# A change to a kernel

A Trainium2 kernel in raw Bass. Each change is traced through the code before it is run; then its result is given, and at the end why.

## The inputs

From the reference program:

~~~python
D_MODEL = 1024
BATCH = 1
SEQ = 512
DEPTH = 2
HEAD_DIM = 64
FOX_HEADS = 6
DIFF_HEADS = 4
DIFF_QK_DIM = 32
DIFF_V_DIM = 64
DSA_HEADS = 6
DSA_KV_DIM = 64
IDX_HEADS = 4
IDX_DIM = 64
DSA_TOPK = 256
ROPE_THETA = 500000.0
ROPE_FRACTION = 4
Q_BLOCK = 128
NORM_EPS = 1e-6
FFN_HIDDEN = -(-8 * D_MODEL // (3 * 256)) * 256
MIX_WIDTH = FOX_HEADS * HEAD_DIM + DIFF_HEADS * DIFF_V_DIM + DSA_HEADS * HEAD_DIM
SPLIT_SIZES = (
    FOX_HEADS * HEAD_DIM,
    FOX_HEADS * HEAD_DIM,
    FOX_HEADS * HEAD_DIM,
    FOX_HEADS,
    DIFF_HEADS * 2 * DIFF_QK_DIM,
    DIFF_HEADS * 2 * DIFF_QK_DIM,
    DIFF_HEADS * DIFF_V_DIM,
    DSA_HEADS * HEAD_DIM,
    DSA_KV_DIM,
    DSA_KV_DIM,
    IDX_HEADS * IDX_DIM,
    IDX_DIM,
    IDX_HEADS,
)
IN_WIDTH = sum(SPLIT_SIZES)
GRID_W = 64
CTX_LEN = 256
ROPE_THETA_2 = 10000.0
A_HEADS = 8
A_KV_HEADS = 2
A_WINDOW = 128
A_BLOCK = 128
B_HEADS = 8
B_Q_LORA = 384
B_KV_LORA = 256
B_NOPE = 64
B_ROPE = 32
B_V = 64
B_BLOCK = 128
def setup_inputs(seed=0):
    out = dict(first_inputs(seed))
    for name, value in second_inputs(seed + 1).items():
        if name != "x":
            out[name + "_2"] = value
    return out
def setup_inputs(seed=0):
    import zlib
    import numpy as np
    out = dict(_drawn_inputs(seed))
    spreads = {}
    factors = {'attn_norm': 4.018,
     'fox_qn': 8.0,
     'fox_kn': 8.0,
     'diff_qn': 8.0,
     'diff_kn': 8.0,
     'diff_lk1': 4.837,
     'diff_lq2': 2.741,
     'diff_subln': 8.0,
     'dsa_qn': 8.0,
     'dsa_kn': 8.0,
     'ffn_norm': 4.813,
     'ctx_2': 3.185,
     'ada_b_2': 8.0,
     'norm_g_2': 8.0,
     'a_sink_2': 8.0,
     'b_q_norm_g_2': 8.0,
     'b_w_uq_2': 5.306,
     'b_kv_norm_g_2': 8.0,
     'c_rpb_2': 8.0}
    for name, (base, spread) in spreads.items():
        noise = np.random.default_rng([zlib.crc32(name.encode()), seed]).standard_normal(out[name].shape)
        drawn = base * np.exp(spread * noise) if base else spread * noise
        out[name] = __import__('jax').numpy.asarray(drawn.astype(out[name].dtype))
    for name, factor in factors.items():
        out[name] = (out[name] * factor).astype(out[name].dtype)
    return out
~~~

## The kernel

This version passes the check below. Parts that the changes do not touch are left out, as marked.

~~~python
from contextlib import ExitStack
import numpy as np
import concourse.bass as bass
from concourse import mybir
F32 = mybir.dt.float32
F32R = mybir.dt.float32r
ALU = mybir.AluOpType
ACT = mybir.ActivationFunctionType
AX = mybir.AxisListType
ds = bass.ds
P = 128
DM = 1024
KD = DM // P
S = 512
# ... lines 15 to 22 left out
NA = NT + NC
# ... lines 24 to 49 left out
CONST_COLS = [("ident", 128), ("tri", 128), ("causal", 512), ("before", 128), ("colmask", 64),
# ... lines 51 to 59 left out
def shape_tables():
# ... lines 61 to 65 left out
    put("ident", i == j)
# ... lines 67 to 105 left out
class Chain:
    def __init__(self, sem):
        self.sem, self.n = sem, 1
    def step(self, ins):
        self.n = self.n + 1
        return ins.then_inc(self.sem, 1)
# ... lines 112 to 114 left out
def build_program(nc, I, consts, out):
    ctx = ExitStack()
    with ctx:
# ... lines 118 to 243 left out
        probs_t2, probs_t3 = ([at(f"probs_t{n}_{i}", [P, 2 * ALL], F32, base + 24576 + 6144 * i) for i in range(2)] for n, base in ((2, B1 + 19200), (3, R2)))
        probs2, probs3 = ([at(f"probs{n}_{i}", [P, 2 * ALL], F32, base + 36864 + 6144 * i) for i in range(2)] for n, base in ((2, B1 + 19200), (3, R2)))
# ... lines 246 to 268 left out
        ps = ctx.enter_context(nc.psum_tensor("ps", [P, 8, 512], F32))
        flat = ps[:].rearrange("p b c -> p (b c)")
# ... lines 271 to 280 left out
        sig = Signals()
        sig.x_loaded = semaphore("x_loaded")
        sig.x_half0 = semaphore("x_half0")
        sig.x_half1 = semaphore("x_half1")
        sig.consts = semaphore("consts")
        sig.pad_done = semaphore("pad_done")
        sig.pad_store = semaphore("pad_store")
        sig.out_stored = semaphore("out_stored")
        sig.out_scaled = semaphore("out_scaled")
        sig.w_high_done = semaphore("w_high_done")
        sig.w_low_done = semaphore("w_low_done")
        sig.w_used = semaphore("w_used")
        sig.bank_done = semaphore("bank_done")
        sig.evac_act = semaphore("evac_act")
        sig.evac_vec = semaphore("evac_vec")
        sig.sq_ready = semaphore("sq_ready")
        sig.sq_added = semaphore("sq_added")
        sig.ctx_copied = semaphore("ctx_copied")
        sig.gate_scaled = semaphore("gate_scaled")
        sig.silu_scaled = semaphore("silu_scaled")
        sig.sum_step = semaphore("sum_step")
        sig.root_ready = semaphore("root_ready")
        sig.inv_ready = semaphore("inv_ready")
        sig.full_ready = semaphore("full_ready")
        sig.part_high = semaphore("part_high")
        sig.part_low = semaphore("part_low")
        sig.ctx_part = semaphore("ctx_part")
        sig.staged_ready = semaphore("staged_ready")
        sig.qk_bank = semaphore("qk_bank")
        sig.qk_ready = semaphore("qk_ready")
        sig.scores_ready = semaphore("scores_ready")
        sig.max_ready = semaphore("max_ready")
        sig.probs_ready = semaphore("probs_ready")
        sig.probs_turned = semaphore("probs_turned")
        sig.turned_ready = semaphore("turned_ready")
        sig.turned_second = semaphore("turned_second")
        sig.sum_inverse = semaphore("sum_inverse")
        sig.o_ready = semaphore("o_ready")
        sig.o_done = semaphore("o_done")
        sig.eps_ready = semaphore("eps_ready")
        sig.parts_squared = semaphore("parts_squared")
        sig.parts_summed = semaphore("parts_summed")
        sig.parts_rooted = semaphore("parts_rooted")
        sig.parts_ready = semaphore("parts_ready")
        sig.gate_signed = semaphore("gate_signed")
        sig.gate_logs = semaphore("gate_logs")
        sig.gate_ready = semaphore("gate_ready")
        sig.gates_summed = semaphore("gates_summed")
        sig.gate_copied = semaphore("gate_copied")
        sig.gate_low = semaphore("gate_low")
        sig.idx_rotated = semaphore("idx_rotated")
        sig.z_store0 = semaphore("z_store0")
        sig.z_store1 = semaphore("z_store1")
        sig.z_load0 = semaphore("z_load0")
        sig.silu_ready = semaphore("silu_ready")
        sig.prod_ready = semaphore("prod_ready")
        sig.bias_load0 = semaphore("bias_load0")
        sig.bias_load1 = semaphore("bias_load1")
        sig.bias_masked = semaphore("bias_masked")
        sig.pool_prep = semaphore("pool_prep")
        sig.mod_ready = semaphore("mod_ready")
        sig.side_landed = semaphore("side_landed")
        sig.ada_landed0 = semaphore("ada_landed0")
        sig.ada_landed1 = semaphore("ada_landed1")
        sig.ada_half = semaphore("ada_half")
        sig.ada_added = semaphore("ada_added")
        sig.ada_done = semaphore("ada_done")
        sig.ada_taken = semaphore("ada_taken")
        sig.cond_ready = semaphore("cond_ready")
        sig.x_turned = semaphore("x_turned")
        sig.w_gated = semaphore("w_gated")
        sig.gate_stored = semaphore("gate_stored")
        sig.gate_landed = semaphore("gate_landed")
        sig.x_copied = semaphore("x_copied")
        sig.idx_staged = semaphore("idx_staged")
        sig.idx_turned = semaphore("idx_turned")
        sig.idx_copied = semaphore("idx_copied")
        sig.idx_scores = semaphore("idx_scores")
        sig.idx_relu = semaphore("idx_relu")
        sig.idx_used = semaphore("idx_used")
        sig.combined = semaphore("combined")
        sig.inverse_wide = semaphore("inverse_wide")
        sig.qk_high = semaphore("qk_high")
        sig.wide_ready = semaphore("wide_ready")
        sig.o_scaled = semaphore("o_scaled")
        sig.fold_ready = semaphore("fold_ready")
        sig.fold_taken = semaphore("fold_taken")
        sig.pair_squared = semaphore("pair_squared")
        sig.pair_summed = semaphore("pair_summed")
        sig.pair_rooted = semaphore("pair_rooted")
        sig.pair_inverse = semaphore("pair_inverse")
        sig.pair_wide = semaphore("pair_wide")
        sig.pair_done = semaphore("pair_done")
        sig.keep_ready = semaphore("keep_ready")
        sig.half_scored = semaphore("half_scored")
        sig.sink_ready = semaphore("sink_ready")
        sig.sink_exp = semaphore("sink_exp")
        sig.rope_staged = semaphore("rope_staged")
        sig.keys_staged = semaphore("keys_staged")
        sig.pair_staged = semaphore("pair_staged")
# ... lines 381 to 390 left out
        ident = cst("ident")
# ... lines 392 to 554 left out
        class Modulation:
# ... lines 556 to 563 left out
            def multiply(self, e, B, g, half, ch):
# ... lines 565 to 567 left out
                for k in range(4 * half, 4 * half + 4):
                    ch.wait(e)
                    for v in range(2):
                        acc, w, c = ada_acc[:, 2 * (g % 2) + v, :], ada_w[:, k, :], cond[:, k, v:v + 1]
                        if k == 0:
                            ins = e.tensor_scalar(acc, w, c, None, ALU.mult)
                        else:
                            ins = e.scalar_tensor_tensor(out=acc, in0=w, scalar=c, in1=acc, op0=ALU.mult, op1=ALU.add)
                        if k % 4 == 3 and v == 1:
                            ins.then_inc(sig.ada_added if half else sig.ada_half, 1)
                        else:
                            ch.step(ins)
# ... lines 580 to 597 left out
        class Part:
# ... lines 599 to 603 left out
            def table(self, base):
                return small[:, base:base + 140].rearrange("p (t g) -> p t g", t=NT)[:, :, self.at:self.at + self.heads]
        class InProduct(Product):
# ... lines 607 to 622 left out
            def columns(self, i):
                return sum(b - a for a, b in IN_GROUPS[i][1])
# ... lines 625 to 647 left out
            def turn_index(self, e, B, c):
# ... lines 649 to 654 left out
                for n, t in enumerate(range(1, NT) if c < 2 else range(NT)):
                    src = proj[:, t, IQ + 128 * c:IQ + 128 * c + 128] if c < 2 else idx_keys[:, t, :]
                    mm = e.transpose(ps[:, bank, n * P:(n + 1) * P], src, ident)
# ... lines 658 to 769 left out
            def prepare(self, e, B, L, ch):
# ... lines 771 to 774 left out
                ch.step(e.tensor_tensor(gate_sel[:].rearrange("p (h w) -> p h w", h=FH), bc(ident[0:70, 0:FH].unsqueeze(2), [70, FH, P]),
                                        bc(ident[0:70, 64:64 + FH].unsqueeze(2), [70, FH, P]), ALU.add))
# ... lines 777 to 813 left out
            def stage_index(self, e, B, ch):
                for c, heads in ((IQ, IH), (IK, 1)):
                    ins = self.turn(e, ch, proj[:, :, c:c + heads * 64].rearrange("p t (h w) -> p t h w", h=heads), heads, 64)
                    if c == IQ:
                        ins.then_inc(sig.idx_rotated, 1)
                        e.wait_ge(sig.idx_rotated, B["idx_rotated"] + 1)
                    else:
                        ch.step(ins)
# ... lines 822 to 829 left out
            def scale(self, e, B, ch, p):
# ... lines 831 to 837 left out
                for n, (name, c, heads) in enumerate(x.gains):
                    y = x.view(c, heads)
                    ins = e.tensor_tensor(y, y, bc(self.row(name).unsqueeze(1).unsqueeze(1), [P, NT, heads, x.width]), ALU.mult)
                    if x.turn or n < len(x.gains) - 1:
                        ch.step(ins)
                if x.turn:
                    ins = self.turn(e, ch, v, x.heads, x.width)
                ins.then_inc(sig.parts_ready, 1)
# ... lines 846 to 994 left out
        class LatentOut(Evac):
# ... lines 996 to 1002 left out
            def counts(self, st):
                n = sum(self.added(self.k0 + m) for m in range(st.tiles))
# ... lines 1005 to 1009 left out
            def scalar(self, e, B, L, st, i, ch):
                e.wait_ge(sig.combined, B["combined"])
                for n, m, t0, nt in st.order():
# ... lines 1013 to 1016 left out
                    ins = e.activation(self.squared(c)[:, t0:t0 + nt], src, ACT.Square)
                    if t0:
                        ins.then_inc(sig.sq_ready, 1)
# ... lines 1020 to 1052 left out
        class QueriesUp(Product):
# ... lines 1054 to 1067 left out
            def scalar(self, e, B, L, ch):
                for b, i, odd in self.each(B):
                    self.cuts(e, b, i, odd, cut_high)
                    if i == 0:
                        bank = self.bank(0, 6)
                        e.wait_ge(sig.sum_step, B["sum_step"] + 1)
                        for g, size in enumerate((QL, KVL)):
                            ins = e.activation(lat_inv[:, g, :], ps[:, bank, g * NA:g * NA + NA], ACT.Sqrt, scale=1.0 / size, bias=eps_col[:, 0:1])
                        ins.then_inc(sig.root_ready, 1)
# ... lines 1077 to 1360 left out
        class WidePairs(Stage):
            ORDER = (("H0", 0), ("T1", 0), ("T1", 1), ("H0", 1), ("T1", 2), ("H1", 0), ("H0", 2), ("H1", 1), ("T0", 0), ("H1", 2), ("T0", 1), ("T0", 2))
            def __init__(self, units, turns, first_turn, prologue, o_all, vector_banks, grid=False, lows=()):
                self.units, self.turns, self.first_turn, self.prologue = units, turns, first_turn, prologue
                self.o_all, self.vector_banks, self.grid, self.lows = o_all, vector_banks, grid, lows
                self.probs, self.probs_t = (probs3, probs_t3) if grid else (probs2, probs_t2)
                self.steps = [(u, j) for u, x in enumerate(units) for j in range(len(x.tiles))]
                self.first, self.final = {}, {}
                for s, (u, j) in enumerate(self.steps):
                    self.first.setdefault(u, s)
                    self.final[u] = s
                self.ends = {s: u for u, s in self.final.items()}
                N, U = len(self.steps), len(units)
                self.N, self.U = N, U
                self.mid = {it: i for i, (it, *_) in enumerate(turns) if i >= prologue}
                self.paired = [self.local(s) and units[self.steps[s][0]].kind != "mla" for s in range(N)]
                self.rest = [2 * self.keys(s) > 512 * self.banks_of(s) for s in range(N)]
                self.sinks = sum(x.kind == "window" for x in units)
                self.spare, prior = {}, None
                for s in range(-1, N):
                    for event in ([("turn", self.mid[s])] if s in self.mid else []) + ([("wide", self.ends[s])] if s in self.ends else []):
                        self.spare[event] = prior
# ... lines 1383 to 1389 stand in the diff
                    self.counts.update({"part_high": 4, "part_low": 4})
                if grid:
                    self.counts.update({"bias_load0": 64 * (U // 2 - 1), "bias_load1": 64 * (U // 2), "bias_masked": U - 1, "max_ready": 2 * N})
                else:
                    self.counts.update({"keys_staged": 2, "rope_staged": 1})
            def unit(self, s):
                return self.units[self.steps[s][0]]
            def tile(self, s):
                u, j = self.steps[s]
                return self.units[u].tiles[j]
            def local(self, s):
                return self.tile(s)[2] * P
            def keys(self, s):
                return self.local(s) + CTX
            def banks_of(self, s):
                return self.vector_banks[self.unit(s).kind]
            def base(self, s):
                return 1536 * (s % 2)
            def start(self, s):
                return self.base(s) + (512 - self.local(s) if self.local(s) else 256)
            def row(self, s, m):
                n = self.keys(s)
                return flat[:, self.start(s) + m * n:self.start(s) + (m + 1) * n]
            def blocks(self, s, m):
# ... lines 1414 to 1419 stand in the diff
                if self.spare[event]:
                    name, k = self.spare[event]
                    e.wait_ge(sems[name], B[name] + k)
            def tensor(self, e, B, L, ch):
                def turn(i, bank):
                    _, _, _, src, rows_, n, staged, _ = self.turns[i]
                    if staged:
                        e.wait_ge(sems[staged[0]], B[staged[0]] + staged[1])
                    for b in range(n):
                        mm = e.transpose(ps[0:rows_, bank, b * P:(b + 1) * P], src(b), ident)
                    mm.then_inc(sig.qk_bank, 1)
                def scores(s):
                    u, j = self.steps[s]
                    x = self.units[u]
                    block, lo, nl, mask = self.tile(s)
                    n, w = self.keys(s), nl * P
                    if j == 0:
                        e.wait_ge(sig.qk_ready, B["qk_ready"] + self.first_turn[x.group])
                    if s == 1:
                        e.wait_ge(sig.qk_ready, B["qk_ready"] + self.prologue)
                    if s >= 2:
                        e.wait_ge(sig.turned_ready, B["turned_ready"] + s - 1)
                        e.wait_ge(sig.turned_second, B["turned_second"] + self.seconds(s - 1))
                    at = self.start(s)
                    here = [flat[:, at:at + w], flat[:, at + n + CTX:at + 2 * n]]
                    there = [flat[:, at + w:at + n], flat[:, at + n:at + n + CTX]]
# ... lines 1446 to 1449 left out
                        for n in range(3):
                            for m in range(2):
                                mm = third(there[m], m, NT, NA, n)
                    elif x.kind == "mla":
                        for m in range(2):
                            for n in range(3):
                                third(here[m], m, lo, lo + nl, n)
                                mm = third(there[m], m, NT, NA, n)
                    else:
                        for where, n in self.ORDER:
                            m = int(where[1])
                            if where == "T0" and n == 0:
                                e.wait_ge(sig.half_scored, B["half_scored"] + sum(map(bool, self.paired[:s + 1])))
                            if where[0] == "H":
                                mm = third(here[m], m, lo, lo + nl, n, mask is None)
                            else:
                                mm = third(there[m], m, NT, NA, n)
                            if where == "T1" and n == 2:
                                mm.then_inc(sig.half_scored, 1)
                        if mask is not None:
                            for m in range(2):
# ... lines 1471 to 1481 stand in the diff
                    e.wait_ge(sig.turned_ready, B["turned_ready"] + s + 1)
                    e.wait_ge(sig.turned_second, B["turned_second"] + self.seconds(s + 1))
                    if j == 0 and u:
                        e.wait_ge(sig.o_done, B["o_done"] + u)
                    for i in range(nb):
                        for m in range(2):
                            b = m * nb + i
                            mm = e.matmul(ps[64 * m:64 * m + 64, 6, j * P:(j + 1) * P], x.value(m, self.blocks(s, m)[i]),
                                          self.probs_t[s % 2][:, b * P:(b + 1) * P], start=i == 0, stop=i == nb - 1)
                    mm.then_inc(sig.o_ready, 1)
                def wide(u):
                    self.spare_bank(e, B, ("wide", u))
                    e.wait_ge(sig.staged_ready, B["staged_ready"] + u + 1)
                    for t in range(len(self.units[u].tiles)):
                        mm = e.transpose(ps[:, 7, t * P:(t + 1) * P], inv_stage2[:, t, :], ident)
                    mm.then_inc(sig.inverse_wide, 1)
                for i in range(self.prologue):
                    turn(i, i)
                keep_warm(e, 6, 10 if self.grid else 4)
                for s in range(-1, self.N + 1):
                    if s == 1:
                        keep_warm(e, 6, 3)
                    if s + 1 < self.N:
# ... lines 1505 to 1507 left out
                    if 0 <= s < self.N:
# ... lines 1509 to 1512 left out
                    if 1 <= s:
                        values(s - 1)
                    if s in self.ends:
                        wide(self.ends[s])
            def scalar(self, e, B, L, ch):
                def copy_turned(i, bank):
                    _, g, dst, _, rows_, n, _, kind = self.turns[i]
                    e.wait_ge(sig.qk_bank, B["qk_bank"] + i + 1)
                    if i >= self.prologue and g >= 2:
                        last = max(s for s in range(self.N) if self.unit(s).group == g - 2)
                        e.wait_ge(sig.scores_ready, B["scores_ready"] + last + 1)
                    src = ps[0:rows_, bank, 0:n * P]
                    if kind == "back":
                        src, dst = backwards(src), dst.rearrange("p b (r c) -> p (b r) c", c=64)
                    elif kind == "two":
                        src = src.rearrange("p (m b c) -> p m b c", m=2, c=P)
                    else:
                        src = src.rearrange("p (b c) -> p b c", c=P)
                    e.activation(dst, src, ACT.Copy).then_inc(sig.qk_high, 1)
                def exps(s):
                    n = self.keys(s)
# ... lines 1534 to 1552 stand in the diff
                def copy_o(u):
                    x = self.units[u]
                    e.wait_ge(sig.o_ready, B["o_ready"] + self.final[u] + 1)
                    if u:
                        e.wait_ge(sig.o_scaled, B["o_scaled"] + u)
                    e.activation(o_raw2[:, 0:x.cols], ps[:, 6, 0:x.cols], ACT.Copy).then_inc(sig.o_done, 1)
                def sink_exp(u):
                    a, b = 2 * self.first[u], 2 * self.final[u] + 2
                    e.wait_ge(sig.sink_ready, B["sink_ready"] + u + 1)
                    e.activation(sink_part[:, a:b], sink_part[:, a:b], ACT.Exp).then_inc(sig.sink_exp, 1)
                def high_part(k):
                    e.wait_ge(sig.o_scaled, B["o_scaled"] + 2 * k + 2)
                    e.activation(o2_hi[:, k, :], o_all2[:, k, :], ACT.Copy).then_inc(sig.part_high, 1)
                def load_z(u):
                    x = self.units[u]
                    if u:
                        e.wait_ge(sig.wide_ready, B["wide_ready"] + u)
                    e.dma_start(z_unit[:, 0:x.cols], z_dram[:, x.chunk, x.t0:x.t0 + x.cols]).then_inc(sig.z_load0, 16)
                def load_bias(p):
                    for m in range(2):
                        for half in range(2):
                            e.dma_start(bias2[p % 2][64 * half:64 * half + 64, m, 1:15, :],
# ... lines 1575 to 1582 left out
                for s in range(-1, self.N + 1):
                    if 0 <= s < self.N and self.rest[s]:
# ... lines 1585 to 1587 left out
                    if s + 1 < self.N:
# ... lines 1589 to 1597 left out
                    if not self.grid and self.N - 6 <= s < self.N - 2:
                        high_part(s - self.N + 6)
            def vector(self, e, B, L, ch):
                def maxima(s):
                    x, (u, j) = self.unit(s), self.steps[s]
                    n, two = self.keys(s), slice(2 * s, 2 * s + 2)
                    e.wait_ge(sig.scores_ready, B["scores_ready"] + s + 1)
                    if not self.grid:
                        both = flat[:, self.start(s):self.start(s) + 2 * n].rearrange("p (m n) -> p m n", m=2)
                        ins = e.tensor_reduce(out=neg_max2[:, two], in_=both, op=ALU.max, axis=AX.X, negate=True)
                        if x.kind == "window":
                            ch.step(ins)
                            ch.wait(e)
                            ins = e.scalar_tensor_tensor(out=neg_max2[:, two], in0=sink[:, x.head:x.head + 2], scalar=-1.0,
                                                         in1=neg_max2[:, two], op0=ALU.mult, op1=ALU.min)
                        ins.then_inc(sig.max_ready, 1)
                        return
                    b = self.base(s)
                    ch.step(e.tensor_reduce(out=seed2[:, two], in_=flat[:, b + 512:b + 1024].rearrange("p (m n) -> p m n", m=2),
                                            op=ALU.max, axis=AX.X))
                    if j == 0:
                        e.wait_ge(sig.bias_masked, B["bias_masked"] + u)
                    ch.wait(e)
                    for m in range(2):
                        a = flat[:, b + 1024 * m:b + 1024 * m + 512]
                        bias = bias2[u % 2][:, m, 7 - 2 * j:15 - 2 * j, :].rearrange("p r c -> p (r c)")
                        c = slice(2 * s + m, 2 * s + m + 1)
                        alone(e)
                        ch.step(e.tensor_tensor_reduce(a, a, bias, 1.0, seed2[:, c], ALU.add, ALU.max, max2[:, c]))
                        ch.wait(e)
                        e.tensor_scalar(neg_max2[:, c], max2[:, c], -1.0, None, ALU.mult).then_inc(sig.max_ready, 1)
                def sink_in(u):
                    x, a, b = self.units[u], 2 * self.first[u], 2 * self.final[u] + 2
                    e.wait_ge(sig.max_ready, B["max_ready"] + self.final[u] + 1)
                    view = lambda t: t[:, a:b].rearrange("p (t m) -> p t m", m=2)
                    e.tensor_tensor(view(sink_part), view(neg_max2), bc(sink[:, x.head:x.head + 2].unsqueeze(1), [P, len(x.tiles), 2]),
# ... lines 1634 to 1640 stand in the diff
                        ch.wait(e)
                    ch.step(e.reciprocal(sums_inv2[:, a:b], sums2[:, a:b]))
                    if u:
                        e.wait_ge(sig.inverse_wide, B["inverse_wide"] + u)
                    ch.wait(e)
# ... lines 1646 to 1653 stand in the diff
                def low_turned(i, bank):
                    _, _, high, _, rows_, n, _, kind = self.turns[i]
                    src, lows = ps[0:rows_, bank, 0:n * P], self.lows[i]
                    e.wait_ge(sig.qk_high, B["qk_high"] + i + 1)
                    if kind == "back":
                        tiles = lambda a: a.rearrange("p b (r c) -> p b r c", c=64)
                        src = src.rearrange("p (b r c) -> p b r c", r=2, c=64)[:, :, :, ::-1]
                        e.tensor_tensor(tiles(lows), src, tiles(high.bitcast(F32)), ALU.subtract).then_inc(sig.qk_ready, 1)
                    elif kind == "two":
                        src = src.rearrange("p (m b c) -> p m b c", m=2, c=P)
                        ch.step(e.tensor_tensor(lows[0], src[:, 0], high[:, 0].bitcast(F32), ALU.subtract))
                        e.tensor_tensor(lows[1], src[:, 1], high[:, 1].bitcast(F32), ALU.subtract).then_inc(sig.qk_ready, 1)
                    else:
                        e.tensor_tensor(lows, src.rearrange("p (b c) -> p b c", c=P), high.bitcast(F32), ALU.subtract).then_inc(sig.qk_ready, 1)
                def low_part(k):
                    e.wait_ge(sig.part_high, B["part_high"] + k + 1)
                    e.tensor_tensor(o2_early_lo[:, k, :], o_all2[:, k, :], o2_hi[:, k, :].bitcast(F32), ALU.subtract).then_inc(sig.part_low, 1)
                def gate_wide(u):
                    x = self.units[u]
                    e.wait_ge(sig.inverse_wide, B["inverse_wide"] + u + 1)
                    e.wait_ge(sig.z_load0, B["z_load0"] + 16 * (u + 1))
# ... lines 1675 to 1688 left out
                for s in range(-1, self.N + 1):
                    if self.grid and s == self.N:
# ... lines 1691 to 1695 left out
                    if s + 1 < self.N:
# ... lines 1697 to 1699 left out
                    if 0 <= s < self.N:
# ... lines 1701 to 1703 left out
                    if not self.grid and self.N - 6 <= s < self.N - 2:
                        low_part(s - self.N + 6)
# ... lines 1706 to 1741 left out
        class Start(Stage):
# ... lines 1743 to 1768 left out
            def tensor(self, e, B, L, ch):
                e.wait_ge(sig.x_loaded, B["x_loaded"] + 16 * FIRST)
                e.transpose(ps[:, 0, 0:127], vecs[:], ident[0:127, 0:127]).then_inc(sig.x_turned, 1)
                for k in range(KD):
# ... lines 1773 to 1777 left out
                    for t in range(NT):
                        mm = e.transpose(ps[:, bank, t * P:(t + 1) * P], x_rows[:, t, k * P:(k + 1) * P], ident)
                    mm.then_inc(sig.x_turned, 1)
                    release(bank, B, ("evac_vec", k + 1))
            def vector(self, e, B, L, ch):
# ... lines 1783 to 1801 left out
                ch.step(e.tensor_copy(ident_r[:], ident))
                ch.step(e.tensor_copy(band_r[:, 0:P], cst("before")))
                ch.step(e.tensor_copy(band_r[:, P:3 * P], cst("causal")[:, 256:512]))
            def scalar(self, e, B, L, ch):
                e.dma_start(con[:, 0:P], consts[:, 0:P]).then_inc(sig.x_loaded, 16)
                for name, w in VEC_ROWS:
                    src = I[name]
                    flat = src.rearrange("a b -> (a b)") if len(src.shape) == 2 else src
                    e.dma_start(vecs[VEC_AT[name]:VEC_AT[name] + w, :], flat.rearrange("(k p) -> k p", p=P)).then_inc(sig.x_loaded, 16)
# ... lines 1811 to 1845 left out
        class CausalPairs(Stage):
# ... lines 1847 to 1849 left out
            def __init__(self):
# ... lines 1851 to 1865 left out
                N, U = len(self.steps), len(self.units)
                self.N, self.U = N, U
                self.mid = {it: i for i, (it, *_) in enumerate(self.turns)}
                self.post = {}
                for u, x in enumerate(self.units):
                    self.post[self.final(u)] = ("wide", u)
                self.post.update({34: ("sum", 0), 36: ("pair_wide", 0), 37: ("pair_wide", 1)})
                self.spare = {}
                prior = None
                for s in range(-4, N):
                    for event in ([("turn", self.mid[s])] if s in self.mid else []) + ([self.post[s]] if s in self.post else []):
                        self.spare[event] = prior
                        kind, i = event
                        prior = {"turn": ("qk_ready", i + 1), "wide": ("wide_ready", i + 1), "sum": ("pair_rooted", 1), "pair_wide": ("pair_done", i + 1)}[kind]
                self.counts = {"qk_bank": len(self.turns), "qk_ready": len(self.turns), "scores_ready": N, "max_ready": N,
                               "probs_ready": N, "probs_turned": N, "turned_second": N, "o_ready": N, "o_done": U,
# ... lines 1882 to 1891 left out
            def final(self, u):
# ... lines 1893 to 1902 left out
            def tensor(self, e, B, L, ch):
                def turn(i):
# ... lines 1905 to 1908 left out
                    for t in range(NT):
                        mm = e.transpose(ps[:, 7, t * P:(t + 1) * P], src(t), ident)
                    mm.then_inc(sig.qk_bank, 1)
                def scores(s):
# ... lines 1913 to 1918 left out
                    if s >= self.SETS:
                        e.wait_ge(sig.turned_second, B["turned_second"] + s - self.SETS + 1)
# ... lines 1921 to 1933 left out
                def turn_probs(s):
                    u, t = self.steps[s]
                    e.wait_ge(sig.probs_ready, B["probs_ready"] + s + 1)
                    for m in range(2):
                        for kt in range(t + 1):
                            mm = e.transpose(ps[:, self.bank(s, m), kt * P:(kt + 1) * P],
                                             probs1[s % 3][:, m, kt * P:(kt + 1) * P], ident)
                    mm.then_inc(sig.probs_turned, 1)
                def values(s):
                    u, t = self.steps[s]
                    x = self.units[u]
                    e.wait_ge(sig.turned_second, B["turned_second"] + s + 1)
# ... lines 1946 to 1951 left out
                    mm.then_inc(sig.o_ready, 1)
                def wide(u):
                    self.spare_bank(e, B, ("wide", u))
                    e.wait_ge(sig.staged_ready, B["staged_ready"] + u + 1)
                    for t in range(NT):
                        mm = e.transpose(ps[:, 7, t * P:(t + 1) * P], inv_stage[u % 2][:, t, :], ident)
                    mm.then_inc(sig.inverse_wide, 1)
                def pair_sum():
                    self.spare_bank(e, B, ("sum", 0))
# ... lines 1961 to 1966 left out
                def pair_wide(c):
                    self.spare_bank(e, B, ("pair_wide", c))
                    e.wait_ge(sig.pair_staged, B["pair_staged"] + c + 1)
                    for t in range(NT):
                        mm = e.transpose(ps[:, 7, t * P:(t + 1) * P], inv_stage[c][:, t, :], ident)
                    mm.then_inc(sig.pair_wide, 1)
                for s in range(-4, self.N + 1):
                    if 0 <= s + self.AHEAD < self.N:
# ... lines 1975 to 1977 left out
                    if 0 <= s < self.N:
# ... lines 1979 to 1983 left out
                    if 1 <= s <= self.N:
                        values(s - 1)
                    if s in self.post:
# ... lines 1987 to 1989 left out
                        elif kind == "sum":
# ... lines 1991 to 1993 left out
            def scalar(self, e, B, L, ch):
# ... lines 1995 to 2000 left out
                def exps(s):
# ... lines 2002 to 2004 left out
                    if s >= 3:
                        e.wait_ge(sig.probs_turned, B["probs_turned"] + s - 2)
                    for m in range(2):
                        c = 2 * s + m
                        ins = e.activation(probs1[s % 3][:, m, 0:n], ps[:, self.bank(s, m), 0:n], ACT.Exp,
                                           bias=neg_max[:, c:c + 1], accum_out=sums[:, c:c + 1])
                        if m == 0:
                            ch.step(ins)
                    ins.then_inc(sig.probs_ready, 1)
                def copy_probs(s):
                    u, t = self.steps[s]
                    n = (t + 1) * P
                    e.wait_ge(sig.probs_turned, B["probs_turned"] + s + 1)
                    if s >= 2:
                        e.wait_ge(sig.o_ready, B["o_ready"] + s - 1)
                    e.activation(probs_t1[s % 2][:, :, 0:n], self.both(s, n), ACT.Copy).then_inc(sig.turned_second, 1)
# ... lines 2021 to 2027 left out
                def copy_o(u):
                    e.wait_ge(sig.o_ready, B["o_ready"] + self.final(u) + 1)
# ... lines 2030 to 2044 left out
                for s in range(-4, self.N + 1):
                    if s - 1 in self.post:
# ... lines 2047 to 2049 left out
                        elif kind == "sum":
                            root()
                    if 0 <= s < self.N:
# ... lines 2053 to 2055 left out
                    if 0 <= s + self.AHEAD < self.N:
# ... lines 2057 to 2063 left out
            def vector(self, e, B, L, ch):
# ... lines 2065 to 2069 left out
                def invert(u):
                    s0, s1 = 2 * NT * u, 2 * NT * (u + 1)
                    e.wait_ge(sig.probs_ready, B["probs_ready"] + self.final(u) + 1)
                    ins = e.reciprocal(sums_inv[:, s0:s1], sums[:, s0:s1])
                    if self.units[u].kind == "diff":
                        ch.step(ins)
                        ch.wait(e)
                        second = sums_inv[:, s0:s1].rearrange("p (t m) -> p t m", m=2)[:, :, 1]
                        ins = e.tensor_scalar(second, second, lam[:, 5:6], None, ALU.mult)
                    ins.then_inc(sig.sum_inverse, 1)
# ... lines 2080 to 2092 left out
                early, rounds = sum(InProduct.EARLY_ROUNDS.values()), 3 * ROUNDS
                done = early
                for s in range(-2, self.N):
                    if s + self.AHEAD < self.N:
# ... lines 2097 to 2146 left out
        class ContextIn(Stage):
# ... lines 2148 to 2166 left out
            def tensor(self, e, B, L, ch):
                e.wait_ge(sig.ctx_part, B["ctx_part"] + 16)
                for c, bank in enumerate(self.BANKS):
                    claim(e, bank)
                    for k in range(2):
                        for t in range(NC):
                            a = 2 * k + t
                            mm = e.transpose(ps[:, bank, a * P:(a + 1) * P], ctx_rows[:, t, (2 * c + k) * P:(2 * c + k + 1) * P], ident)
# ... lines 2175 to 2179 left out
        class ModNorm(Stage):
# ... lines 2181 to 2204 left out
            def scalar(self, e, B, L, ch):
# ... lines 2206 to 2221 left out
                for k in range(KD):
                    e.wait_ge(sig.full_ready, B["full_ready"] + k + 1)
                    for src, nt, t0, v in self.halves:
                        ins = e.activation(h2_hi[:, k, t0:t0 + nt], mod_full[:, k % 2, t0:t0 + nt], ACT.Identity, bias=self.shift(k, v))
                    ins.then_inc(sig.part_high, 1)
                    if k == 4:
                        cut_high(e, B, 1, 2048)
            def tensor(self, e, B, L, ch):
# ... lines 2230 to 2236 left out
                for v, (bank, tiles) in enumerate(zip(self.wide_banks, (range(NT), range(NT, NA)))):
# ... lines 2238 to 2241 left out
                    for c, t in enumerate(tiles):
                        mm = e.transpose(ps[:, bank, c * P:(c + 1) * P], mod_stage[:, t, :], ident)
                    mm.then_inc(sig.inverse_wide, 1)
                    release(bank, B, ("full_ready", KD))
            def vector(self, e, B, L, ch):
# ... lines 2247 to 2251 left out
                def full(k):
# ... lines 2253 to 2256 left out
                    for src, nt, t0, v in self.halves:
                        if k == 0:
                            e.wait_ge(sig.inverse_wide, B["inverse_wide"] + v + 1)
                        ins = e.scalar_tensor_tensor(out=mod_full[:, k % 2, t0:t0 + nt], in0=src[:, k, :], scalar=self.gain(k, v),
                                                     in1=ps[:, self.wide_banks[v], 0:nt], op0=ALU.mult, op1=ALU.mult)
                    ins.then_inc(sig.full_ready, 1)
                def low(k):
                    e.wait_ge(sig.part_high, B["part_high"] + k + 1)
                    for src, nt, t0, v in self.halves:
                        ins = e.scalar_tensor_tensor(out=h2_lo[:, k, t0:t0 + nt], in0=mod_full[:, k % 2, t0:t0 + nt], scalar=self.shift(k, v),
                                                     in1=h2_hi[:, k, t0:t0 + nt].bitcast(F32), op0=ALU.add, op1=ALU.subtract)
                    ins.then_inc(sig.part_low, 1)
# ... lines 2269 to 2290 left out
        class Rotary2(Stage):
# ... lines 2292 to 2295 left out
            def vector(self, e, B, L, ch):
                for n, (x, h, pr, f) in enumerate(self.parts):
                    cs, sn = (bc(cst(g + f).rearrange("p (t d) -> p t d", t=NT).unsqueeze(2), [P, NT, h, pr]) for g in ("cos", "sin"))
                    tmps = [self.tmp[:, i, :, 0:h * pr].rearrange("p t (h d) -> p t h d", h=h) for i in range(4)]
                    ins = rotate(e, ch, x[:, :, :, :, 0], x[:, :, :, :, 1], cs, sn, tmps)
                    if n < len(self.parts) - 1:
                        ch.step(ins)
                ins.then_inc(sig.combined, 1)
# ... lines 2304 to 2316 left out
        class RowsProduct(WideProduct):
# ... lines 2318 to 2376 left out
            def tensor(self, e, B, L, ch):
                for bank in range(2 * NT):
# ... lines 2379 to 2383 left out
                    for c in range(4):
                        e.matmul(ps[:, bank, c * P:(c + 1) * P], x_t[:, 4 * h + c, t * P:(t + 1) * P], ident, start=c == 0, stop=False, is_transpose=True)
# ... lines 2386 to 2556 left out
        def enter(e, B, before, but=()):
            for n in sorted({n for s in before for n, v in s.counts.items() if v and n not in STREAM + but}):
                e.wait_ge(sems[n], B[n])
        def run(e, engine, ch, barrier=True):
# ... lines 2561 to 2595 left out
        PIPELINED = ("qk_bank", "scores_ready", "max_ready", "probs_ready", "probs_turned", "turned_ready", "o_ready", "o_done")
        HEAD_START = 16
        SIGNALS = {
            "sync": ["consts", "x_half0", "x_half1", "side_landed", "ada_landed0", "ada_landed1", "out_stored", "gate_stored", "gate_landed"],
            "scalar": ["x_loaded", "out_scaled", "turned_second", "o_done", "sq_ready", "root_ready", "part_high", "qk_ready", "qk_high", "probs_ready", "parts_squared", "parts_rooted", "gate_logs", "gate_copied", "z_store0",
                       "z_store1", "silu_ready", "cond_ready", "idx_copied", "idx_relu", "evac_act", "ctx_part", "ctx_copied", "wide_ready", "fold_ready", "pair_rooted", "sink_exp"],
            "vector": ["eps_ready", "parts_summed", "parts_ready", "gate_signed", "gate_ready", "gate_low", "idx_rotated", "idx_staged", "ada_taken", "ada_half", "ada_added", "inv_ready", "full_ready", "part_low", "gate_scaled", "max_ready", "turned_ready", "sum_inverse",
                       "prod_ready", "x_copied", "w_gated", "mod_ready", "idx_used", "combined", "evac_vec", "keys_staged", "pair_inverse", "pair_done", "keep_ready", "sink_ready"],
            "tensor": ["ada_done", "bank_done", "sum_step", "qk_bank", "scores_ready", "probs_turned", "o_ready", "gates_summed",
# ... lines 2605 to 2607 left out
        assert sorted(sum(SIGNALS.values(), [])) == sorted(n for n in names if not n.startswith(("w_high", "w_low", "w_used", "bias_load", "z_load", "pad_")))
# ... lines 2609 to 2645 left out
~~~

## The check

Each version is built for the chip and then run in the instruction-level simulator with its race detector on. The run must end, and the outputs must be finite and agree with the reference within bounds. A version can fail by a data race, a semaphore race, a deadlock, NaN or inf, wrong values, a read of memory that it has not written, or a refusal by the build. The simulator fills memory that was never written with NaN and refuses most reads of bytes that still belong to an earlier tile.

## Change 1, to the kernel above

~~~diff
--- before.py
+++ after.py
@@ -1383,7 +1383,7 @@
                         prior = ("qk_ready" if event[0] == "turn" else "wide_ready", event[1] + 1)
                 T = len(turns)
                 self.counts = {"qk_bank": T, "qk_ready": T, "scores_ready": N, "half_scored": sum(map(bool, self.paired)), "max_ready": N,
-                               "probs_ready": N, "probs_turned": N, "turned_ready": N, "turned_second": sum(self.rest), "o_ready": N,
+                               "probs_ready": 2 * N, "probs_turned": 2 * N, "turned_ready": N, "turned_second": sum(self.rest), "o_ready": N,
                                "o_done": U, "inverse_wide": U, "wide_ready": U, "o_scaled": U, "staged_ready": U,
                                "qk_high": T, "z_load0": 16 * U, "sink_ready": self.sinks, "sink_exp": self.sinks}
                 if not grid:
@@ -1414,6 +1414,8 @@
                 _, lo, nl, _ = self.tile(s)
                 here, there = list(range(lo, lo + nl)), [NT, NT + 1]
                 return here + there if m == 0 else there + here
+            def firsts(self, s):
+                return min(512 * self.banks_of(s), 2 * self.keys(s))
             def seconds(self, s):
                 return sum(self.rest[:s])
             def spare_bank(self, e, B, event):
@@ -1471,11 +1473,16 @@
                                 mm = e.matmul(here[m], ident_r[:], mask, start=False, stop=True)
                     mm.then_inc(sig.scores_ready, 1)
                 def turn_probs(s):
-                    e.wait_ge(sig.probs_ready, B["probs_ready"] + s + 1)
-                    for b in range(2 * self.keys(s) // P):
+                    nb = self.keys(s) // P
+                    e.wait_ge(sig.probs_ready, B["probs_ready"] + 2 * s + 1)
+                    for b in range(2 * nb):
+                        if b == min(nb, 4):
+                            e.wait_ge(sig.probs_ready, B["probs_ready"] + 2 * s + 2)
                         mm = e.transpose(flat[:, self.base(s) + b * P:self.base(s) + (b + 1) * P],
                                          self.probs[s % 2][:, b * P:(b + 1) * P], ident)
-                    mm.then_inc(sig.probs_turned, 1)
+                        if (b + 1) * P == self.firsts(s) and b + 1 < 2 * nb:
+                            mm.then_inc(sig.probs_turned, 1)
+                    mm.then_inc(sig.probs_turned, 1 if self.rest[s] else 2)
                 def values(s):
                     u, j = self.steps[s]
                     x, nb = self.units[u], self.keys(s) // P
@@ -1534,19 +1541,17 @@
                     if not self.grid:
                         e.wait_ge(sig.max_ready, B["max_ready"] + s + 1)
                     if s >= 2:
-                        e.wait_ge(sig.probs_turned, B["probs_turned"] + s - 1)
+                        e.wait_ge(sig.probs_turned, B["probs_turned"] + 2 * s - 2)
                     for m in range(2):
                         c = 2 * s + m
                         if self.grid:
                             e.wait_ge(sig.max_ready, B["max_ready"] + c + 1)
                         ins = e.activation(self.probs[s % 2][:, m * n:(m + 1) * n], self.row(s, m), ACT.Exp,
                                            bias=neg_max2[:, c:c + 1], accum_out=sums2[:, c:c + 1])
-                        if m == 0:
-                            ch.step(ins)
-                    ins.then_inc(sig.probs_ready, 1)
+                        ins.then_inc(sig.probs_ready, 1)
                 def copy_probs(s):
                     a, b = 512 * self.banks_of(s), 2 * self.keys(s)
-                    e.wait_ge(sig.probs_turned, B["probs_turned"] + s + 1)
+                    e.wait_ge(sig.probs_turned, B["probs_turned"] + 2 * s + 2)
                     if s >= 2:
                         e.wait_ge(sig.o_ready, B["o_ready"] + s - 1)
                     e.activation(self.probs_t[s % 2][:, a:b], flat[:, self.base(s) + a:self.base(s) + b], ACT.Copy).then_inc(sig.turned_second, 1)
@@ -1634,7 +1639,7 @@
                                     ALU.add).then_inc(sig.sink_ready, 1)
                 def invert(u):
                     a, b = 2 * self.first[u], 2 * self.final[u] + 2
-                    e.wait_ge(sig.probs_ready, B["probs_ready"] + self.final[u] + 1)
+                    e.wait_ge(sig.probs_ready, B["probs_ready"] + 2 * self.final[u] + 2)
                     if self.units[u].kind == "window":
                         e.wait_ge(sig.sink_exp, B["sink_exp"] + u + 1)
                         ch.step(e.tensor_tensor(sums2[:, a:b], sums2[:, a:b], sink_part[:, a:b], ALU.add))
@@ -1646,8 +1651,8 @@
                     dst = inv_stage2[:, 0:len(self.units[u].tiles), :].rearrange("p t (m d) -> p (t m) d", m=2)
                     e.tensor_copy(dst, bc(sums_inv2[:, a:b].unsqueeze(2), [P, b - a, 64])).then_inc(sig.staged_ready, 1)
                 def copy_probs(s):
-                    n = min(512 * self.banks_of(s), 2 * self.keys(s))
-                    e.wait_ge(sig.probs_turned, B["probs_turned"] + s + 1)
+                    n = self.firsts(s)
+                    e.wait_ge(sig.probs_turned, B["probs_turned"] + 2 * s + 1)
                     if s >= 2:
                         e.wait_ge(sig.o_ready, B["o_ready"] + s - 1)
                     e.tensor_copy(self.probs_t[s % 2][:, 0:n], flat[:, self.base(s):self.base(s) + n]).then_inc(sig.turned_ready, 1)
~~~

### Trace

Step 1. The hunks in order.
- `counts`: `probs_ready` and `probs_turned` go from N to 2 * N.
- New `firsts(s)`: the column count `min(512 * banks_of, 2 * keys)`.
- `turn_probs`: waits for 2s+1, then for 2s+2 at `b == min(nb, 4)`. It signals `probs_turned` once at column `firsts`, and by 1 or 2 at the end. It touches the three PSUM banks at `base(s)` and `probs[s % 2]`.
- Scalar `exps`: the wait becomes 2s-2. Each m increments `probs_ready`, and the `ch.step` for m == 0 goes.
- Scalar `copy_probs`: waits for 2s+2.
- `invert`: waits for `2 * final + 2`.
- Vector `copy_probs`: waits for 2s+1 and copies `firsts(s)` columns.

Step 2. Counts against increments. `probs_ready` is raised by `ins.then_inc(sig.probs_ready, 1)` inside `for m in range(2)`, which is 2 per step and 2N in all. For `probs_turned`, `rest[s]` is `2 * keys > 512 * banks`.
- rest true: `firsts = 512 * banks`. With one bank, `(b + 1) * P == 512` at b = 3, and 4 < 2nb holds because 2n > 512. One increment there plus one at the end makes 2. With two banks the hit is at b = 7, with the same total.
- rest false: `firsts = 2n`. Equality comes only at b = 2nb-1, where `b + 1 < 2 * nb` is false, so only the final increment of 2 fires.

Both cases give 2 per step. A bank count of zero would lose the early increment, but the vector copy `[:, 0:n]` would then be empty, while `turned_ready` is counted at N. The `vector_banks` values themselves are left out.

Step 3. Does an early transpose overwrite scores that the second exponential still reads? The region is `base + b * P`.
- local 0: n = 256 and `start = base + 256`. Row 0 is base+256..512 and row 1 is base+512..768, in the second bank. nb = 2, so b = 0, 1 write base..base+256 before the second wait. That is the first bank only.
- local 128: n = 384, start = base+384, row 1 at base+768..1152. b = 0..2 write base..base+384.
- local 256: n = 512, row 1 begins at base+768. b = 0..3 write base..base+512.
- local 384 and 512: row 1 begins at base+768 again. `min(nb, 4)` is 4, so early writes end at base+512.

In every case the early PE writes stay in the first bank. ACT's m = 1 read lies in the second and third. The Trainium skill's PSUM page makes two engines collide only on one bank and quadrant, so these are apart. Row 0's own scores, which reach into the first bank, are covered by the 2s+1 wait: that increment is attached to the exponential itself and fires at its completion.

Step 4. Grid mode: could VectorE still be working in the first bank? `seed2` reads b+512..1024 before either m. For m = 0 the `tensor_tensor_reduce` works on b..b+512 and is followed by `ch.wait(e)` and the negation that raises `max_ready`. Scalar waits `c + 1` before the exponential. So the first bank is free by the time `probs_ready` reaches 2s+1. The m = 1 reduction works at b+1024, the third bank, which the early transposes do not touch. That closes.

Step 5. SBUF side. Early transposes read `probs[s % 2][:, b * P:(b + 1) * P]` with b < nb, inside columns 0..n that m = 0 wrote. The m = 1 exponential writes n..2n. No overlap. From `min(nb, 4)` on, the 2s+2 wait covers both rows; for nb = 3 the switch comes at b = 3, the first block of row 1.

Step 6. VectorE now copies while PE goes on. With rest true and one bank, `probs_turned` reaches 2s+1 at the completion of the transpose b = 3. MATMULs complete in program order, so blocks 0..3 have landed. The copy reads base..base+512 while PE writes from base+512: different banks, since `firsts` is then a multiple of 512. Scalar reads from `a = 512 * banks` only after 2s+2. With rest false the value jumps from 2s to 2s+2, so the 2s+1 wait passes only after every block, which is what it needs.

VectorE's read of the first bank might overlap something of ACT's: exp m = 1 of step s. At most that reads banks two and three, while with two banks VectorE also reads the second. But b = 7 in PE order comes after the wait for 2s+2, so that exponential has ended. With one bank, b = 3 comes before that wait when nb is 4 or more, and VectorE then reads only the first bank.

Step 7. Buffer reuse. `exps(s)` for s = 2 waits 2: step 0 completely turned, so `probs[0]` may be rewritten. At s = N-1 it waits 2N-4, which is steps 0..N-3. Correct. `scores(s)` waits on `turned_ready` and `turned_second`, unchanged. `probs_t` reuse waits on `o_ready`, also unchanged. `values` waits on both copies of the step.

Step 8. `ch.step` removed at m = 0. `Chain.step` raises `n` only together with its increment, so waits on the chain remain consistent. m = 1 reads different scores and `sums2` columns, so it needs no wait on m = 0. `invert` waits for `2 * final + 2`, which covers both accumulator columns of the last step, and earlier steps through ACT's FIFO. The end-of-stage waits in `enter` use the counts of step 2.

Step 9. Deadlock? PE's extra wait at b = `min(nb, 4)` needs exp m = 1, which needs `scores(s)` and, for grid, the m = 1 maximum. Neither needs anything from PE after the early transposes. The old code waited for the same event before its first transpose, so no cycle is added. VectorE's wait is weaker than before.

Step 10. Semaphore race? `probs_ready` is raised only by ScalarE and `probs_turned` only by TensorE, each in order. Each threshold has one meaning.

Step 11. Legality of `then_inc(sig.probs_turned, 1 if self.rest[s] else 2)`. The skill's overview says compute semaphores increment by 1, and every other printed compute increment is 1. It comes into use at least for a local-0 tile, where 2n = 512. Whether the builder refuses a 2 on an engine instruction is not shown; the overview does not call it a build check. This remains a doubt, with no printed line turning it into a failure. Other users of the two semaphores in the left-out lines cannot be checked.

Step 12. Weighing. The riskiest new access is the first bank's transposes beside the m = 1 exponential. `if b == min(nb, 4)` together with `start(s)` closes it, since row 1 never begins below base+512. The increment by 2 is the remaining risk, and would show as a refusal by the build. The forecast is a pass.

Verdict before the run: it passes the check (chance of passing: 81 in 100).

### Result

The version passed the check.

## Why change 1 passed

A near version failed with a data race:

~~~text
PsumBankConflict: PSUM bank conflict (core 0): PE WRITE(ps) and the earlier Activation READ(ps) both use PSUM bank 4, partitions 0-31, and nothing orders them: the earlier instruction is Activation instruction #806 and engine PE is only synchronized with Activation instructions through #805.
Prior Instruction I-2644 : ACT Activation out=[dt.float32@probs2_1_171_set+640:[[1536, 128], [1, 640]], dt.float32@sums2_194_set+3:[[96, 128], [1, 1]]] in=[dt.float32@ps_set+2304:[[4096, 128], [1, 640]], dt.float32@neg_max2_193_set+3:[[96, 128], [1, 1]], 1, 0] func=ActivationFunctionType.Exp  update:S[probs_ready]++1
[cut]
~~~

From that version to this one:

~~~diff
--- before.py
+++ after.py
@@ -1475,11 +1475,12 @@
                 def turn_probs(s):
                     nb = self.keys(s) // P
-                    for m in range(2):
-                        e.wait_ge(sig.probs_ready, B["probs_ready"] + 2 * s + m + 1)
-                        for b in range(m * nb, (m + 1) * nb):
-                            mm = e.transpose(flat[:, self.base(s) + b * P:self.base(s) + (b + 1) * P],
-                                             self.probs[s % 2][:, b * P:(b + 1) * P], ident)
-                            if (b + 1) * P == self.firsts(s) and b + 1 < 2 * nb:
-                                mm.then_inc(sig.probs_turned, 1)
+                    e.wait_ge(sig.probs_ready, B["probs_ready"] + 2 * s + 1)
+                    for b in range(2 * nb):
+                        if b == min(nb, 4):
+                            e.wait_ge(sig.probs_ready, B["probs_ready"] + 2 * s + 2)
+                        mm = e.transpose(flat[:, self.base(s) + b * P:self.base(s) + (b + 1) * P],
+                                         self.probs[s % 2][:, b * P:(b + 1) * P], ident)
+                        if (b + 1) * P == self.firsts(s) and b + 1 < 2 * nb:
+                            mm.then_inc(sig.probs_turned, 1)
                     mm.then_inc(sig.probs_turned, 1 if self.rest[s] else 2)
                 def values(s):
~~~

The change could most easily have broken where TensorE starts turning a step's probabilities after only the first exponential, while the second still reads scores in the same PSUM set. `if b == min(nb, 4):` followed by the wait for `2 * s + 2` keeps it right. Unless `local` is 0, row 1 starts at base+768; for `local` 0 it starts at base+512. Four 128-column blocks end at base+512, so early writes stay in the first bank.

The near version waited per row and so put all nb blocks before the second wait. Its message shows an Exp reading `ps_set+2304`, 640 columns wide, with accumulator column 3: step 1, m = 1, base 1536, n = 640, nb = 5. Block b = 4 writes columns 2048 to 2175, which is bank 4. The Exp reads 2304 to 2943, which is banks 4 and 5. The columns are disjoint but the bank is shared. PE was synchronized only through #805 and the read is #806. The message prints no PE operand, so b = 4 is the likely writer. In this version b = 4 waits first.

The deciding rule is that unordered accesses by two engines may not share a bank and quadrant. The PSUM page states it, and the message names the bank and partitions 0-31.

The trace in hindsight. The forecast was right. Step 3 decided it: for each width it set the early blocks against row 1's start and found them in different banks, with `min(nb, 4)` as the limit, which is exactly what the near version lacked. Step 11's doubt is settled for build and simulator: an increment of 2, which any step with `rest` false issues, was not refused. The run says nothing of that increment on a chip, where the overview page's plain statement is 1 for compute semaphores. Step 2 left the `vector_banks` values open and step 11 other users of the two semaphores, since those lines are left out; the pass shows no fault from either.

To carry over. When one wait is split so that TensorE may overwrite part of a PSUM region while another engine still reads the rest, check bank edges and not just columns: the early part must share no bank and quadrant with the remaining read, for every tile width.
